# A change to a kernel

A Trainium2 kernel in raw Bass. Each change is traced through the code before it is run; then its result is given, and at the end why.

## The inputs

From the reference program:

~~~python
D_MODEL = 2048
BATCH = 1
SEQ = 128
DEPTH = 1
DEC_BATCH = 1
DEC_SEQ = 512
PAST_LEN = 128
GRID_W = 64
NA_HEADS = 8
NA_HEAD_DIM = 128
NA_WIN_ROWS = 8
NA_WIN_COLS = 16
MLA_HEADS = 8
MLA_NOPE_DIM = 128
MLA_ROPE_DIM = 64
MLA_V_DIM = 128
Q_LORA = 512
KV_LORA = 512
NA_WIDTH = NA_HEADS * NA_HEAD_DIM
MLA_WIDTH = MLA_HEADS * MLA_V_DIM
MIX_WIDTH = NA_WIDTH + MLA_WIDTH
IN_COLS = 3 * NA_WIDTH + Q_LORA + KV_LORA + MLA_ROPE_DIM
D_FF = -(-8 * D_MODEL // (3 * 256)) * 256
ROPE_THETA = 10000.0
LN_EPS = 1e-5
RMS_EPS = 1e-6
ALPHA = (2.0 * DEPTH) ** 0.25
BETA = (8.0 * DEPTH) ** -0.25
Q_BLOCK = 128
NA_SCALE = NA_HEAD_DIM ** -0.5
MLA_SCALE = (MLA_NOPE_DIM + MLA_ROPE_DIM) ** -0.5
kernel_name = "hybrid_natten_mla_dit_step"
_drawn_inputs = setup_inputs
def setup_inputs(seed: int = 0) -> dict:
    key = jax.random.key(seed)
    ks = jax.random.split(key, 32)
    nrm = lambda k, shape, s: jax.random.normal(k, shape, jnp.float32) * s
    return {
        "x_prompt": nrm(ks[0], (BATCH, SEQ, D_MODEL), 1.0),
        "x_sample": nrm(ks[1], (DEC_BATCH, DEC_SEQ, D_MODEL), 1.0),
        "cache_na_k": nrm(ks[2], (DEC_BATCH, DEPTH, PAST_LEN, NA_HEADS, NA_HEAD_DIM), 1.0),
        "cache_na_v": nrm(ks[3], (DEC_BATCH, DEPTH, PAST_LEN, NA_HEADS, NA_HEAD_DIM), 1.0),
        "cache_mla_ckv": nrm(ks[4], (DEC_BATCH, DEPTH, PAST_LEN, KV_LORA), 1.0),
        "cache_mla_krope": nrm(ks[5], (DEC_BATCH, DEPTH, PAST_LEN, MLA_ROPE_DIM), 1.0),
        "c": nrm(ks[6], (DEC_BATCH, D_MODEL), 1.0),
        "c_ctx": nrm(ks[7], (D_MODEL,), 1.0),
        "w_mod": nrm(ks[8], (DEPTH, D_MODEL, 6 * D_MODEL), 0.5 * D_MODEL ** -0.5),
        "b_mod": nrm(ks[9], (DEPTH, 6 * D_MODEL), 0.02),
        "w_in": nrm(ks[10], (DEPTH, D_MODEL, IN_COLS), D_MODEL ** -0.5),
        "q_a_norm": 1.0 + nrm(ks[11], (DEPTH, Q_LORA), 0.02),
        "kv_a_norm": 1.0 + nrm(ks[12], (DEPTH, KV_LORA), 0.02),
        "w_q_b": nrm(ks[13], (DEPTH, Q_LORA, MLA_HEADS * (MLA_NOPE_DIM + MLA_ROPE_DIM)), Q_LORA ** -0.5),
        "w_kv_b": nrm(ks[14], (DEPTH, KV_LORA, MLA_HEADS * (MLA_NOPE_DIM + MLA_V_DIM)), KV_LORA ** -0.5),
        "na_rpb": nrm(ks[15], (DEPTH, NA_HEADS, 2 * NA_WIN_ROWS - 1, 2 * NA_WIN_COLS - 1), 0.1),
        "w_o": nrm(ks[16], (DEPTH, MIX_WIDTH, D_MODEL), BETA * MIX_WIDTH ** -0.5),
        "ln1_g": 1.0 + nrm(ks[17], (DEPTH, D_MODEL), 0.02),
        "ln1_b": nrm(ks[18], (DEPTH, D_MODEL), 0.02),
        "w_gu": nrm(ks[19], (DEPTH, D_MODEL, 2 * D_FF), D_MODEL ** -0.5),
        "w_down": nrm(ks[20], (DEPTH, D_FF, D_MODEL), BETA * D_FF ** -0.5),
        "ln2_g": 1.0 + nrm(ks[21], (DEPTH, D_MODEL), 0.02),
        "ln2_b": nrm(ks[22], (DEPTH, D_MODEL), 0.02),
    }
def setup_inputs(seed=0):
    import zlib
    import numpy as np
    out = dict(_drawn_inputs(seed))
    spreads = {}
    factors = {'cache_na_k': 8.0,
     'cache_na_v': 7.28,
     'cache_mla_ckv': 8.0,
     'cache_mla_krope': 8.0,
     'q_a_norm': 8.0,
     'kv_a_norm': 2.909,
     'w_q_b': 4.693,
     'na_rpb': 64.0,
     'ln1_g': 7.555,
     'ln1_b': 7.64,
     'ln2_g': 7.684,
     'ln2_b': 7.808}
    for name, (base, spread) in spreads.items():
        noise = np.random.default_rng([zlib.crc32(name.encode()), seed]).standard_normal(out[name].shape)
        drawn = base * np.exp(spread * noise) if base else spread * noise
        out[name] = __import__('jax').numpy.asarray(drawn.astype(out[name].dtype))
    for name, factor in factors.items():
        out[name] = (out[name] * factor).astype(out[name].dtype)
    return out
~~~

## The kernel

This version passes the check below. Parts that the changes do not touch are left out, as marked.

~~~python
import concourse.bass as bass
from concourse import mybir
from contextlib import ExitStack
P = 128
D = 2048
KD = D // P
LAT = 512
CTX = 128
T = LAT + CTX
TT = T // P
LT = LAT // P
HT = T // 2
NH = 8
GRID = 64
WR, WC = 8, 16
RPB = (2 * WR - 1) * (2 * WC - 1)
LORA = 512
KL = LORA // P
ROPE = 64
# ... lines 20 to 35 left out
B_KR = B_QL + 8
B_QR = B_KR + 1
B_VM = B_QR + 2
B_HEAD = B_VM + 4
B_WO = B_HEAD + NH
B_END = B_WO + 4 * 8
# ... lines 42 to 48 stand in the diff
    if b < 8:
        return [16 + b]
# ... lines 51 to 81 left out
    earlier = [folds(v) for v in FOLDED[:FOLDED.index(u)] if u < 9 and MOD_BUF[v] == MOD_BUF[u]]
    return max(earlier, default=0)
# ... lines 84 to 101 left out
TOK_BANKS = [0, 1, 2, 3, 7]
# ... lines 103 to 108 left out
COLS = GRID // LT
class Chain:
    def __init__(self, engine, sem):
        self.engine, self.sem, self.n, self.i, self.per = engine, sem, 0, None, 0
    def link(self, ins):
        ins.then_inc(self.sem, 1)
        self.n += 1
        self.engine.wait_ge(self.sem, self.n if self.i is None else self.i * self.per + self.n)
# ... lines 117 to 130 left out
def build(nc, wstream, xT, xtok, cond, bmod, rpb, kcT, vc, ckvcT, krcT, lncol, lnrow, latg, bcol, rope, cap, ident, sel,
# ... lines 132 to 135 left out
    PAD = GRID - WC
    rpbpad = nc.dram_tensor("rpbpad", (PAD + NH * RPB + PAD,), f32, kind="Internal").ap()
    tbl = nc.dram_tensor("tbl", (NH, COLS, 2 * WR - 1, 3 * COLS), f32, kind="Internal").ap()
# ... lines 139 to 143 left out
    with ctx:
        def sb(name, shape, dt=f32, scope=ctx):
            return scope.enter_context(nc.sbuf_tensor(name, shape, dt))
        def sem(name):
            return ctx.enter_context(nc.semaphore(name))
# ... lines 149 to 153 left out
        idt = sb("idt", [P, P])
# ... lines 155 to 157 left out
        stat = sb("stat", [P, TT, 4, 6])
# ... lines 159 to 168 left out
        conds = sb("conds", [P, 2, KD, 2], f32, wsc)
# ... lines 170 to 173 left out
        mcol = sb("mcol", [P, 2, 32], f32, wsc)
        mod1 = sb("mod1", [P, 2 * KD, 2], f32, wsc)
# ... lines 176 to 182 stand in the diff
        nq = ExitStack()
        qT = sb("qT", [P, T], f32, nq)
        kT = sb("kT", [P, KEYS], f32, nq)
        nq.close()
        qh = sb("qh", [P, T], f32r, att)
# ... lines 188 to 197 stand in the diff
        mx = sb("mx", [P, 3, 4], f32, att)
        rs = sb("rs", [P, 3, 4], f32, att)
        s1 = ExitStack()
# ... lines 201 to 211 stand in the diff
        ckvh = sb("ckvh", [P, KL, KEYS], f32r, s2)
        ckvl = sb("ckvl", [P, KL, KEYS], f32r, s2)
        qlh = sb("qlh", [P, KL, T], f32r, s2)
        qll = sb("qll", [P, KL, T], f32r, s2)
# ... lines 216 to 281 left out
        kvl = acc[:, 0:TT * LORA].rearrange("p (t c) -> p t c", t=TT)
        ql = acc[:, TT * LORA:2 * TT * LORA].rearrange("p (t c) -> p t c", t=TT)
# ... lines 284 to 295 left out
        krf = pb[:, 0, :]
# ... lines 297 to 299 left out
        xs = acc[:, :].rearrange("p (t c) -> p t c", t=TT)
# ... lines 301 to 309 left out
        banks = ctx.enter_context(nc.psum_tensor("banks", [P, 8, 512], f32))
        ps = [banks[:, i, :] for i in range(8)]
        def pair(a, n):
            return banks[:, a:a + 2, 0:n]
        def halves(x):
# ... lines 315 to 322 stand in the diff
        used = sem("used")
        act_own = sem("act_own")
        dve_own = sem("dve_own")
        consts_in = sem("consts_in")
# ... lines 327 to 330 left out
        cond_ready = sem("cond_ready")
        modrow_ready = sem("modrow_ready")
# ... lines 333 to 340 left out
        unit_set = sem("unit_set")
# ... lines 342 to 368 left out
        lat_evac = sem("lat_evac")
        lat_rt = sem("lat_rt")
        kvl_ready = sem("kvl_ready")
        ql_ready = sem("ql_ready")
# ... lines 373 to 378 left out
        tr_done = sem("tr_done")
        tr_hi = sem("tr_hi")
        tr_lo = sem("tr_lo")
# ... lines 382 to 447 left out
        def mraw(n):
            return mraw6[:, n % 8, :] if n % 8 < 6 else mraw2[:, n % 8 - 6, :]
# ... lines 450 to 475 left out
        def act_of(u, kk):
            hi, lo = [x[:, u, kk * HT:(kk + 1) * HT] for x in (acth, actl)]
# ... lines 478 to 520 left out
        def fslot_free(p):
            return DOWN.index((3, p - 7)) + 1
        def down_row(d):
            c, p = (DOWN + LAST)[d]
            g, kp = divmod(p, 2)
            return B_FF + GROUP * g + 16 + (4 * kp + c if g == NG - 1 else 2 * c + kp)
# ... lines 527 to 533 stand in the diff
        def pair_half(x, n):
            return x.rearrange("p (u h c) -> p u h c", u=2, h=2)[:, :, n, :]
# ... lines 536 to 542 left out
        def _(sp):
            for n in range(64):
                c, b = divmod(n, 8)
                if b == 4:
                    if c >= 3:
                        sp.wait_ge(h_ready, 2 * c - 4)
                    sp.dma_start(xring[:, c % 3], xT[:, 2 * c:2 * c + 2, :]).then_inc(x_in[c % 3], 16)
                if b == 6:
                    if c >= 4:
# ... lines 552 to 558 stand in the diff
                                 wstream[row].rearrange("p (k c) -> p k c", k=2)[:, :, c % 2 * 256:(c % 2 + 1) * 256]
                                 ).then_inc(mod_loaded[n % 8], 16)
            def stream_load(p):
                sp.wait_ge(lo_ready, p - 3)
                sp.dma_start(raw[:, p % 4, :], wstream[stream_row(p)]).then_inc(loaded[p % 4], 16)
            for p in range(B_V + 8, len(ORDER)):
                stream_load(p)
            def gu_load(i, jj):
                for q in range(4):
                    if i is None and jj == 0:
                        sp.wait_ge(lo_ready, max(p for p in range(len(ORDER)) if p % 4 == q) + 1)
                    elif i is None and jj == 1:
                        if q < 3:
                            sp.wait_ge(pw_lo, q + 1)
                        else:
                            sp.wait_ge(plain_done, 1)
                    elif i is None and jj == 2:
                        sp.wait_ge(glo, 2 * (q + 1))
                    elif q == 0:
                        sp.wait_ge(t_ready, at(i, 16, 4 * (jj - PLAIN) - 2))
                    elif q == 2:
                        sp.wait_ge(glo, at(i, 4 * HALF, PIECES + HALF * (jj - PLAIN - 1) + 12))
                    row = B_FF + 4 * jj + q
                    sp.dma_start(raw[:, q, :], wstream[row if i is None else i * GROUP + row]).then_inc(gu_in[q], 16)
# ... lines 583 to 604 left out
            for d in range(N_DOWN + 8):
# ... lines 606 to 609 left out
                else:
                    sp.wait_ge(dlo, d - 3)
                sp.dma_start(raw[:, d % 4, :], wstream[down_row(d)]).then_inc(d_in[d % 4], 16)
# ... lines 613 to 616 left out
            for t in range(LT - 1):
                sp.wait_ge(yp_ready, 2 * t + 2)
                sp.dma_start(y[t], xs[:, t, :]).then_inc(y_out, 16)
            for c in range(4):
                if c == 1:
                    sp.wait_ge(yp_ready, 2 * LT)
                    sp.dma_start(y[LT - 1], xs[:, LT - 1, :]).then_inc(y_out, 16)
                sp.wait_ge(y_ready, c + 1)
                sp.dma_start(y[LT][:, c * 512:(c + 1) * 512], xs[:, LT, c * 512:(c + 1) * 512]).then_inc(y4_out, 16)
            sp.wait_ge(y_out, 16 * LT)
            sp.wait_ge(y4_out, 64)
        @block.gpsimd
        def _(pool):
# ... lines 630 to 636 left out
            def gate_out(g):
                pool.wait_ge(grow_ready, g + 1)
# ... lines 639 to 644 stand in the diff
            pool.wait_ge(mod1_psum, 8)
            for a in range(NH):
                src = bass.AP(tensor=rpbpad.tensor, offset=PAD + a * RPB - 1,
                              ap=[[2 * WC - 1, 2 * WR - 1], [-1, COLS], [1, 3 * COLS]])
                pool.dma_start(tbl[a].rearrange("c m x -> m c x"), src).then_inc(tbl_in, 16)
            pool.wait_ge(tbl_in, 16 * (3 + NH))
            for a in range(NH):
                src = bass.AP(tensor=tbl.tensor, offset=(a * COLS * (2 * WR - 1) + WR - 1) * 3 * COLS,
                              ap=[[(2 * WR - 1) * 3 * COLS, COLS], [-3 * COLS, WR], [1, 3 * P]])
                pool.dma_start(near[a].rearrange("(r c) x -> c r x", r=WR), src).then_inc(tbl_in, 16)
            pool.wait_ge(h_ready, KD)
            pool.memset(PT[:, 1, 3 * P:4 * P], 0.0).then_inc(unit_set, 1)
# ... lines 657 to 664 left out
            pool.dma_start(idt[:, :], ident).then_inc(na_consts_in, 16)
# ... lines 666 to 729 left out
            def residual_in(c):
                cols = slice(c * 512, (c + 1) * 512)
# ... lines 732 to 773 left out
            for c in range(4):
# ... lines 775 to 778 left out
                cols = slice(c * 512, (c + 1) * 512)
                pool.dma_start(gb[:, :, :], lnrow[0:1, 0:2, cols].to_broadcast([P, 2, 512])).then_inc(ln_in, 16)
                pool.dma_start(xs[:, :, cols], x1v[:, :, cols]).then_inc(x1_in, 16)
# ... lines 782 to 790 left out
            for t in range(LT):
                pool.wait_ge(xn_ready, 5 + t + 1)
                nc.gpsimd.tensor_tensor(xs[:, t, :], xs[:, t, :], lng, ALU.mult).then_inc(yp_ready, 1)
                pool.wait_ge(yp_ready, 2 * t + 1)
                nc.gpsimd.tensor_tensor(xs[:, t, :], xs[:, t, :], lnb[:, :], ALU.add).then_inc(yp_ready, 1)
# ... lines 796 to 798 left out
        @block.scalar
# ... lines 800 to 806 stand in the diff
                    act.wait_ge(used, at(i, 4, n - 1))
                if n == B_KR:
                    for half in range(2):
                        ins = nc.scalar.activation(kr_part(n, half)[:, :, 0, :], kr_raw(n, half), ACT.Copy)
                    ins.then_inc(hi_ready, 1)
                else:
# ... lines 813 to 828 stand in the diff
                if k >= 3:
                    act.wait_ge(h_ready, k - 2)
                for dst, src, c in ((by_column(pb[:, k % 3, 0:LAT], True), by_column(x_of(k)[:, 0:LAT], False), 0),
                                    (pb[:, k % 3, LAT:T], x_of(k)[:, LAT:T], 1)):
                    ins = nc.scalar.activation(dst, src, ACT.Identity, scale=mod1[:, KD + k, c:c + 1],
                                               bias=mod1[:, k, c:c + 1])
                own.link(ins)
            def h_high(k):
                if k % 2 == 0:
                    act.wait_ge(h_scaled, k // 2 + 1)
# ... lines 839 to 846 stand in the diff
                    if b == 2:
# ... lines 848 to 850 left out
                    if b == 5:
                        split(None, B_V + c - 1)
# ... lines 853 to 856 left out
            for b in range(6, 16):
                if b % 8 == 7:
                    c = b // 8
                    for t, bank in enumerate(TOK_BANKS):
# ... lines 861 to 864 left out
                        nc.scalar.activation(vall[:, dst, c * 512:(c + 1) * 512], ps[bank][:, :],
                                             ACT.Copy).then_inc(v_evac, 1)
# ... lines 867 to 930 left out
            def copy_chunk(dst, c):
                for t, bank in enumerate(TOK_BANKS):
# ... lines 933 to 936 left out
                    nc.scalar.activation(dst[:, t, :], ps[bank][:, :], ACT.Copy).then_inc(lat_evac, 1)
            def norm_chunk(dst, c):
                for t in range(TT):
                    if t == 0:
                        act.wait_ge(lat_evac, c * TT + TT)
                    own.link(nc.scalar.activation(sq, dst[:, t, :], ACT.Square, accum_out=small[:, t:t + 1]))
                if c:
                    act.wait_ge(kvl_ready, 1)
                nc.scalar.activation(small[:, 8:8 + TT], small[:, 0:TT], ACT.Sqrt, scale=1.0 / LORA,
                                     bias=RMS_EPS).then_inc(lat_rt, 1)
            for b in range(17):
                if b == 7:
                    copy_chunk(kvl, 0)
                if b == 15:
                    copy_chunk(ql, 1)
                if b == 16:
                    norm_chunk(ql, 1)
                    act.wait_ge(used, B_KR + 1)
                    for half in range(2):
                        ins = nc.scalar.activation(krf[:, half * HT:(half + 1) * HT], ps[half][:, 0:HT], ACT.Copy)
                    ins.then_inc(krf_evac, 1)
                if B_KVL + b + 2 < B_QR:
                    split(None, B_KVL + b + 2)
                if b < 8:
                    stage(None, NH - 1, b, True)
# ... lines 962 to 975 stand in the diff
                else:
                    dst = qlh[:, :, t * P:(t + 1) * P]
                nc.scalar.activation(dst, src, ACT.Copy).then_inc(tr_hi, 1)
            act.wait_ge(mla_in, 48)
            nc.scalar.activation(krS[:, LAT:LAT + CTX], krs[:, :], ACT.Copy)
            nc.scalar.activation(ckvh[:, :, LAT:LAT + CTX], ckvs[:, :, :], ACT.Copy).then_inc(tr_hi, 1)
            split(None, B_QR + 2)
            for t, bank in enumerate(QR_BANKS):
                tile_done(act, qr_done, 0, t, LT, B_QR + 2)
                if t == 0:
                    act.wait_ge(tr_lo, 2 * TT)
                nc.scalar.activation(ql[:, t, :], ps[bank][:, :], ACT.Copy).then_inc(qr_evac, 1)
            split(None, B_QR + 3)
            act.wait_ge(tr_done, 2 * TT + 1)
            nc.scalar.activation(krS[:, 0:LAT], ps[4][:, :], ACT.Copy)
            nc.scalar.activation(krS[:, LAT + CTX:KEYS], ps[5][:, 0:CTX], ACT.Copy).then_inc(krt_evac, 1)
            for c in range(2):
                split(None, B_VM + 2 * c + 2)
                for t, bank in enumerate(QR_BANKS + [4]):
# ... lines 995 to 997 left out
                    nc.scalar.activation(vm[:, t, c * 512:(c + 1) * 512], ps[bank][:, :], ACT.Copy).then_inc(vm_evac, 1)
# ... lines 999 to 1085 left out
            def plain_silu(j):
                if j:
                    act.wait_ge(gused, PIECES)
                for h in range(2):
                    bank = ps[4 + h] if j else ps[2 * h]
# ... lines 1091 to 1106 left out
            def gu_hi(i, j, h):
                u, half = divmod(h, 2)
# ... lines 1109 to 1120 left out
            def gu_body(i, j):
                first = i is None and j == PLAIN
                for h in range(HALF):
# ... lines 1124 to 1133 left out
                    if h in (5, 7, 9):
                        act.wait_ge(gused, gu_at(i, j, h - 3))
                        e, bank = {5: (j % 2, 0), 7: (2, 2), 9: (3, 3)}[h]
# ... lines 1137 to 1211 left out
        def _(dve):
            V = nc.vector
            own = Chain(dve, dve_own)
            def split(i, n):
                dve.wait_ge(hi_ready, at(i, 4, n + 1))
                if n == B_KR:
                    dve.wait_ge(na_consts_in, 16 * NA_CONSTS)
                    V.tensor_tensor(id2, idt[:, 0:ROPE], idt[:, ROPE:P], ALU.add)
                    for half in range(2):
                        v = kr_part(n, half)
                        ins = V.tensor_tensor(v[:, :, 1, :], kr_raw(n, half), v[:, :, 0, :].bitcast(f32), ALU.subtract)
                    ins.then_inc(lo_ready, 1)
                else:
                    V.tensor_tensor(lo_of(n), raw[:, slot_of("w", n), :], hi_of(n).bitcast(f32),
                                    ALU.subtract).then_inc(lo_ready, 1)
# ... lines 1227 to 1253 left out
            def fold(u):
                dve.wait_ge(lo_ready, POS[("m", 8 * u + 7)] + 1)
                if 4 <= u < 12:
                    out = part[:, u // 4, :].rearrange("p (q u c j) -> p u c j q", q=4, u=4, c=2)[:, u % 4]
                    src = macc_of(u).rearrange("p c (j q i) -> p c j q i", j=4, i=32)
                    out, src = out.rearrange("p c j q -> p (c j) q"), src.rearrange("p c j q i -> p (c j) q i")
                else:
                    out = part[:, 0, :].rearrange("p (c u b) -> p u c b", c=2, u=4)[:, u % 4]
                    src = macc_of(u).rearrange("p c (b i) -> p c b i", i=32)
                V.tensor_reduce(out, src, AX.X, ALU.add, apply_transpose=True).then_inc(folded, 1)
            def gate_band(g):
                dve.wait_ge(msum, (1, 4)[g])
                dve.wait_ge(brow_in, 32 * (g + 1))
                V.tensor_tensor(gband[:, :], ps[4][:, 0:32], gband[:, :], ALU.add).then_inc(grow_ready, 1)
            dve.wait_ge(cond_exp, 1)
# ... lines 1269 to 1280 stand in the diff
            def shift_scale(c):
# ... lines 1282 to 1284 left out
                k = slice(2 * c, 2 * c + 2)
                V.tensor_tensor(mod1[:, k, :], psum1[:, k, :], bc[:, k, :], ALU.add)
                k = slice(KD + 2 * c, KD + 2 * c + 2)
                own.link(V.scalar_tensor_tensor(out=mod1[:, k, :], in0=psum1[:, k, :], scalar=1.0, in1=bc[:, k, :],
                                                op0=ALU.add, op1=ALU.add))
            def h_even(k):
# ... lines 1291 to 1293 left out
                for dst, src, c in ((by_column(pb[:, k % 3, 0:LAT], True), by_column(x_of(k)[:, 0:LAT], False), 0),
                                    (pb[:, k % 3, LAT:T], x_of(k)[:, LAT:T], 1)):
                    ins = V.tensor_scalar(dst, src, mod1[:, KD + k, c:c + 1], mod1[:, k, c:c + 1], ALU.mult, ALU.add)
                ins.then_inc(h_scaled, 1)
            def h_low(k):
                dve.wait_ge(h_hi, k + 1)
# ... lines 1300 to 1307 stand in the diff
                        h_even(2 * c - 2)
                    if b == 4:
                        h_low(2 * c - 2)
                    if b == 5:
                        split(None, B_V + c - 1)
# ... lines 1313 to 1381 left out
            def both(x, nh):
# ... lines 1383 to 1398 left out
            for b in range(17):
                if B_KVL + b + 2 < B_QR:
                    split(None, B_KVL + b + 2)
# ... lines 1402 to 1406 left out
                if b == 9:
                    norm_chunk(kvl, 0, kvl_ready)
# ... lines 1409 to 1426 stand in the diff
                own.link(rotate(krr[:, t, :], kr[:, t, :], krr[:, LT, 0:ROPE], t, 1))
            V.tensor_copy(twice(krr[:, LT, :], 1), both(kr[:, LT, :], 1)).then_inc(kr_ready, 1)
            dve.wait_ge(tr_hi, 2 * TT + 1)
            V.tensor_tensor(ckvl[:, :, LAT:LAT + CTX], ckvs[:, :, :], ckvh[:, :, LAT:LAT + CTX].bitcast(f32),
                            ALU.subtract).then_inc(tr_lo, 1)
            split(None, B_QR + 2)
            def rotary_low(t):
                for half in range(2):
                    dve.wait_ge(qrt_evac, 2 * t + half + 1)
                    q = qrS[ROPE:P, 4 * half:4 * half + 4, t * P:(t + 1) * P]
                    V.tensor_tensor(q, ps[5 + half][ROPE:P, :].rearrange("p (h q) -> p h q", h=4), q.bitcast(f32),
                                    ALU.subtract).then_inc(qrt_lo, 1)
            for t in range(TT):
                dve.wait_ge(qr_evac, t + 1)
                if t < LT:
                    if t:
                        dve.wait_ge(qr_roped, t)
                    rotate(qrd(t), ql[:, t, :], sq, t, NH).then_inc(qr_roped, 1)
                else:
                    rotary_low(0)
                    V.tensor_copy(twice(qrd(t), NH), both(ql[:, t, :], NH)).then_inc(qr_roped, 1)
# ... lines 1448 to 1506 left out
            def plain_low(x):
                dve.wait_ge(pw_hi, x + 1)
                V.tensor_tensor(pwl[x], raw[:, x, :], pwh[x].bitcast(f32), ALU.subtract).then_inc(pw_lo, 1)
            def mod2_parts():
# ... lines 1511 to 1516 left out
                cols = lambda x: mcol[:, x, :].rearrange("p (u c j) -> p u c j", u=4, c=2)
# ... lines 1518 to 1526 left out
                own.link(V.tensor_tensor(bsc, mod2[:, KD:2 * KD, :], lb, ALU.mult))
                own.link(V.tensor_tensor(mod2[:, 0:KD, :], mod2[:, 0:KD, :], bsc, ALU.add))
                V.tensor_tensor(mod2[:, KD:2 * KD, :], mod2[:, KD:2 * KD, :], lg, ALU.mult).then_inc(mod2_ready, 1)
            for b in range(32):
                if b < 7:
                    for k in (range(4) if b == 0 else range(2 * b + 2, 2 * b + 4)):
# ... lines 1533 to 1538 stand in the diff
                    dve.wait_ge(xs_in, 16 * (c + 1))
                    if c == 0:
                        dve.wait_ge(gate_in, 48)
                    for t, bank in enumerate(TOK_BANKS):
                        tile_done(dve, wo_done, c * LT, t, LT, B_WO + 8 * c + 8)
                        V.tensor_tensor(tmp[:, t % 2, 0:512], ps[bank][:, :], gate[:, t // LT, cols],
# ... lines 1545 to 1547 left out
                        if c < 3 or t < LT:
                            wo_sum(c, t)
# ... lines 1550 to 1561 stand in the diff
                if b < 3:
                    fold(9 + b)
                if b == 2:
# ... lines 1565 to 1573 stand in the diff
                if n < KD:
                    ins = V.tensor_scalar(a[:, 0:3 * P], o[:, 0:3 * P], mod2[:, KD + k, 0:1], mod2[:, k, 0:1],
# ... lines 1576 to 1581 left out
            def a_low(n):
                h = n // KD
                hi, lo = plain_act(n)
                dve.wait_ge(a_hi, n + 1)
                V.tensor_tensor(lo, staged(n)[:, h * HT:(h + 1) * HT], hi.bitcast(f32), ALU.subtract).then_inc(a_ready, 1)
            def plain_f(j):
                dve.wait_ge(silu_done, j + 1)
                for h in range(2):
                    v, bank = fst[:, j, h * HT:(h + 1) * HT], ps[6 + h] if j else ps[2 * h + 1]
                    ins = V.tensor_tensor(v, v, bank[:, 0:HT], ALU.mult)
                ins.then_inc(f_ready, 1)
            def piece_low(q):
                x, u = divmod(q, 2)
                dve.wait_ge(ghi, q + 1)
                V.tensor_tensor(ring(ringl, q % 4), gu[:, 4 * x:4 * x + 4, u, :], ring(ringh, q % 4).bitcast(f32),
                                ALU.subtract).then_inc(glo, 1)
# ... lines 1598 to 1613 left out
            def gu_lo(i, j, h):
                u, half = divmod(h, 2)
# ... lines 1616 to 1724 left out
            def d_split(d):
                dve.wait_ge(dhi, d + 1)
                hi, lo = dw(d)
# ... lines 1728 to 1737 left out
            def evac(m, t, c):
                cols = slice(c * 512, (c + 1) * 512)
# ... lines 1740 to 1801 left out
            for c in range(4):
                cols = slice(c * 512, (c + 1) * 512)
# ... lines 1804 to 1809 left out
        def _(pe):
            mm = nc.tensor.matmul
# ... lines 1812 to 1817 left out
            def quarter_sums(group, bank, last):
                pe.wait_ge(folded, folds(last))
                mm(ps[bank][:, 0:32], part[:, group, :], fold4[:, :], start=True, stop=True).then_inc(msum, 1)
# ... lines 1821 to 1832 left out
            def feat_block(n, bh, bl, k0, first, last, before=None, after=None, widths=(HT, HT), banks=(0, 1, 2, 3), b2=None,
                           outs=range(4)):
                for o in outs:
                    if before:
                        before(o)
                    half, w = o % 2, widths[o // 2]
                    xh, xl = (bh, bl) if o < 2 or b2 is None else b2
                    for kk in range(4):
                        c = slice(kk * 256 + o // 2 * P, kk * 256 + o // 2 * P + P)
                        m = slice(half * w, (half + 1) * w)
                        ins = mm3(ps[banks[o]][:, 0:w], hi_of(n)[:, c], lo_of(n)[:, c], xh[:, k0 + kk, m],
                                  xl[:, k0 + kk, m], first and kk == 0, last and kk == 3)
# ... lines 1845 to 1860 stand in the diff
                    pe.wait_ge(consts_in, 16 * CONSTS)
# ... lines 1862 to 1868 stand in the diff
                    arrived(None, B_V + b)
                    pe.wait_ge(h_ready, 2 * b + 2)
                o, bank = slice(t * P, (t + 1) * P), TOK_BANKS[t]
                for kk in range(2):
                    w = slice(kk * 512, (kk + 1) * 512)
                    ins = mm3(ps[bank][:, :], hh[:, 2 * b + kk, o], hl[:, 2 * b + kk, o], hi_of(B_V + b)[:, w],
                              lo_of(B_V + b)[:, w], b == 0 and kk == 0, b == 7 and kk == 1)
                if t == TT - 1:
                    ins.then_inc(used, 1)
# ... lines 1878 to 1892 stand in the diff
                value_tile(6, t)
            for t in range(TT):
                value_tile(7, t)
            for b in range(8):
                n = B_V + 8 + b
                arrived(None, n)
                tok_block(n, hh, hl, 2 * b, b == 0, b == 7, TOK_BANKS,
                          before=(lambda t: pe.wait_ge(v_evac, t + 1)) if b == 0 else None,
# ... lines 1901 to 1907 stand in the diff
                def scores():
                    if s < 5:
# ... lines 1910 to 1929 left out
                        if not na:
                            if s < LT:
                                mla_scores(ps[bk][:, 0:HT], slice(0, HT))
                                mla_scores(ps[bk + 1][:, 0:HT], slice(HT, T)).then_inc(scores_ready, 1)
# ... lines 1934 to 1967 left out
                if s == 7:
# ... lines 1969 to 1981 left out
                    mm(ps[bk + 1][:, 0:CTX], vh[:, 5, :], PTc[:, :], start=True, stop=True).then_inc(pv_ready, 1)
            def na_iter(i, stages):
                for g in range(4):
# ... lines 1985 to 1998 left out
                    feat_block(n, hh, hl, 4 * g, g == 0, g == 3, before=before, outs=(2, 3)).then_inc(used, 1)
# ... lines 2000 to 2003 left out
            pe.wait_ge(na_consts_in, 16 * NA_CONSTS)
# ... lines 2005 to 2010 stand in the diff
                if b < 16:
# ... lines 2012 to 2017 left out
                    elif q == 0:
                        before = lambda t: pe.wait_ge(lat_evac, t + 1)
                    ins = tok_block(n, hh, hl, 2 * q, q == 0, q == 7, TOK_BANKS, before=before,
                                    after=(lambda t, ins: ins.then_inc(lat_done, 1)) if q == 7 else None)
                    ins.then_inc(used, 1)
                else:
                    for half in range(2):
                        pe.wait_ge(lat_evac, TT + half + 1)
                        m = slice(half * HT, (half + 1) * HT)
                        for k in range(KD):
                            both = (lo_of(n) if k >= KD // 2 else hi_of(n))[:, k % (KD // 2) * P:(k % (KD // 2) + 1) * P]
# ... lines 2029 to 2034 stand in the diff
                        ins = mm(ps[4][:, t * ROPE:(t + 1) * ROPE], krf[:, t * P:(t + 1) * P], id2, start=True, stop=True)
# ... lines 2036 to 2051 stand in the diff
                tok_block(n, qlh, qll, 2 * q, q == 0, q == 1, QR_BANKS,
                          before=(lambda t: pe.wait_ge(tr_lo, TT + t + 1)) if q == 0 else None,
# ... lines 2054 to 2059 left out
            ins.then_inc(tr_done, 1)
# ... lines 2061 to 2069 left out
            for c in range(2):
                for q in range(2):
# ... lines 2072 to 2074 left out
                    if not c and not q:
                        pe.wait_ge(mla_in, 48)
                        pe.wait_ge(tr_lo, 2 * TT + 1)
# ... lines 2078 to 2245 left out
            def gu_body(i, j):
                for h in range(HALF):
                    u, half = divmod(h, 2)
# ... lines 2249 to 2273 left out
            def down_part(m, d, p, t, first, last):
                hi, lo = dw(d)
# ... lines 2276 to 2373 left out
def _constants(np):
    f32 = np.float32
    half = ROPE // 2
# ... lines 2377 to 2389 left out
    sel = np.zeros((5, 2 + 2 * P), f32)
    for r, (a, b) in enumerate([(1, 0), (0, 1), (1, 0), (0, 1), (1, 1)]):
        sel[r, 0], sel[r, 1] = a, b
# ... lines 2393 to 2401 left out
    ins = [nc.dram_tensor("in_" + n, arrays[n].shape, mybir.dt.float32, kind="ExternalInput").ap() for n in _NAMES]
# ... lines 2403 to 2409 left out
~~~

## The check

Each version is built for the chip and then run in the instruction-level simulator with its race detector on. The run must end, and the outputs must be finite and agree with the reference within bounds. A version can fail by a data race, a semaphore race, a deadlock, NaN or inf, wrong values, a read of memory that it has not written, or a refusal by the build. The simulator fills memory that was never written with NaN and refuses most reads of bytes that still belong to an earlier tile.

## Change 1, to the kernel above

~~~diff
--- before.py
+++ after.py
@@ -42,7 +42,6 @@
 B_FF = W_ROW + B_END + 128
 V_MODS = [0] * 6 + [1] * 2 + [2] * 6 + [1] * 2
 WO_MODS = [0 if b < 4 or b > 27 or b in (6, 7, 14, 15, 22, 23) else 1 if b in (4, 5, 8, 16) else 2 for b in range(32)]
-WO_FOLDS = {14: [12], 22: [13], 28: [14, 15]}
 MOD_BUF = [0, 1, 2, 3, 2, 3, 0, 1, 0, 2, 3, 1, 0, 1, 2, 3]
 FOLDED = [0, 1, 4, 5, 6, 7, 2, 3, 8, 9, 10, 11, 12, 13, 14, 15]
 def lat_mods(b):
@@ -176,7 +175,7 @@
         att = ExitStack()
         matt = ExitStack()
         mraw2 = sb("mraw2", [P, 2, 1024], f32, matt)
-        selt = sb("selt", [5, 2 + 2 * P], f32, matt)
+        selt = sb("selt", [P, 2], f32, matt)
         matt.close()
         ropet = sb("ropet", [P, 2, LT, ROPE], f32, att)
         kst = sb("kst", [P, P], f32, att)
@@ -188,10 +187,6 @@
         kh = sb("kh", [P, KEYS], f32r, att)
         vh = sb("vh", [P, 6, P], f32, att)
         pb = sb("pb", [P, 3, T], f32, att)
-        matt2 = ExitStack()
-        sb("mhi_to_384", [P, 32], f32, matt2)
-        mhi = sb("mhi", [P, 3, 1024], f32r, matt2)
-        matt2.close()
         PT = sb("PT", [P, 5, LAT], f32, att)
         PTc = sb("PTc", [P, P], f32, att)
         ost = sb("ost", [P, T], f32, att)
@@ -201,11 +196,10 @@
         hh = sb("hh", [P, KD, T], f32r, s1)
         hl = sb("hl", [P, KD, T], f32r, s1)
         s1m = ExitStack()
-        mlo = sb("mlo", [P, 3, 1024], f32r, s1m)
-        modrow = sb("modrow", [4, 2, 512], f32, s1m)
+        modrow = sb("modrow", [P, 2, 512], f32, s1m)
         s1m.close()
         macc1 = sb("macc1", [P, 4, 2, 512], f32, s1)
-        condw = sb("condw", [P, KD, 4], f32r, s1)
+        condw = sb("condw", [P, KD, 32], f32, s1)
         condf = sb("condf", [P, KD, 2], f32, s1)
         s1.close()
         s2 = ExitStack()
@@ -315,8 +309,6 @@
             return x.rearrange("p (b c) -> p b c", b=2)
         mod_loaded = [sem(f"mod_loaded{i}") for i in range(8)]
         loaded = [sem(f"loaded{i}") for i in range(4)]
-        mod_hi = sem("mod_hi")
-        mod_lo = sem("mod_lo")
         mod_used = sem("mod_used")
         hi_ready = sem("hi_ready")
         lo_ready = sem("lo_ready")
@@ -527,7 +519,7 @@
         def down_bank(m):
             return ps[(m + 4) % 8]
         MOD_BANKS = [4, 5]
-        CONSTS = 1
+        CONSTS = 4
         NA_CONSTS = 10 + 5 * WR
         def by_column(x, w):
             return x.rearrange("p (j r c) -> p r j c", j=LT, r=WR) if w else x.rearrange("p (r j c) -> p r j c", r=WR, j=LT)
@@ -552,7 +544,7 @@
                         sp.wait_ge(lo_ready, c - 3)
                     sp.dma_start(raw[:, c % 4, :], wstream[stream_row(c)]).then_inc(loaded[c % 4], 16)
                 if n >= 8:
-                    sp.wait_ge(mod_lo, n - 7)
+                    sp.wait_ge(mod_used, (n - 8) // 2 + 1)
                 for u in range(2):
                     row = 32 * u + 8 * (c // 2) + b
                     sp.dma_start(mraw(n).rearrange("p (k u c) -> p k u c", k=2, u=2)[:, :, u, :],
@@ -639,6 +631,11 @@
                 for c in range(2):
                     pool.dma_start(modg[c, g * D:(g + 1) * D].rearrange("(p i) -> p i", i=32),
                                    gband[64 * c:64 * c + 64, :]).then_inc(grow_out, 16)
+            pool.memset(condw[:, :, :], 0.0).then_inc(unit_set, 1)
+            pool.memset(selt[:, :], 0.0).then_inc(unit_set, 1)
+            pool.wait_ge(unit_set, 2)
+            for j in range(4):
+                pool.dma_start(selt[32 * j:32 * j + 2, :], sel[0:2, 0:2]).then_inc(consts_in, 16)
             for lo, n, src in ((0, PAD, 0), (PAD, NH * RPB, 0), (PAD + NH * RPB, PAD, 0)):
                 pool.dma_start(rpbpad[lo:lo + n], rpb[src:src + n]).then_inc(tbl_in, 16)
             pool.wait_ge(tbl_in, 16 * 3)
@@ -800,7 +797,6 @@
         def _(act):
             own = Chain(act, act_own)
             act.dma_start(condf[:, :, :], cond).then_inc(cond_in, 16)
-            act.dma_start(selt[:, :], sel).then_inc(consts_in, 16)
             def split(i, n):
                 act.wait_ge(loaded[slot_of("w", n)], at(i, 32, in_count("w", n)))
                 if i is not None or n >= B_V + 2:
@@ -813,16 +809,11 @@
                     nc.scalar.activation(hi_of(n), raw[:, slot_of("w", n), :], ACT.Copy).then_inc(hi_ready, 1)
             act.wait_ge(cond_in, 16)
             nc.scalar.activation(conds[:, 0], condf[:, :, :], ACT.Exp, scale=-1.0).then_inc(cond_exp, 1)
-            def mod_split(n):
-                act.wait_ge(mod_loaded[n % 8], 32 * (n // 8 + 1))
-                if n >= 3:
-                    act.wait_ge(mod_used, n - 2)
-                nc.scalar.activation(mhi[:, n % 3, :], mraw(n), ACT.Copy).then_inc(mod_hi, 1)
             def mod_row(c):
-                act.wait_ge(mod_used, 8 * c + 8)
+                act.wait_ge(mod_used, 4 * c + 4)
                 if c >= 2:
                     act.wait_ge(mod1_psum, c - 1)
-                nc.scalar.activation(modrow[:, c % 2, :], ps[MOD_BANKS[c % 2]][0:4, :], ACT.Copy).then_inc(modrow_ready, 1)
+                nc.scalar.activation(modrow[:, c % 2, :], ps[MOD_BANKS[c % 2]][:, :], ACT.Copy).then_inc(modrow_ready, 1)
             def h_odd(k):
                 act.wait_ge(h_scaled, k // 2 + 1)
                 act.wait_ge(x_in[k // 2 % 3], 16 * (k // 6 + 1))
@@ -839,8 +830,6 @@
                 nc.scalar.activation(hh[:, k, :], pb[:, k % 3, :], ACT.Copy).then_inc(h_hi, 1)
             for m in range(72):
                 c, b = divmod(m, 8)
-                if c < 8:
-                    mod_split(m)
                 if m == 3:
                     act.dma_start(bcols[:, :], bcol).then_inc(cond_in, 16)
                 if c:
@@ -962,14 +951,15 @@
                 if b == 8:
                     norm_chunk(kvl, 0)
             split(None, B_QR)
-            split(None, B_QR + 1)
             act.wait_ge(krf_turned, 1)
             nc.scalar.activation(kr, ps[4][:, 0:TT * ROPE].rearrange("p (t c) -> p t c", t=TT),
                                  ACT.Copy).then_inc(kr_evac, 1)
             for j in range(2 * TT):
                 t = j % TT
+                if j == TT:
+                    split(None, B_QR + 1)
                 act.wait_ge(tr_done, j + 1)
-                src = ps[j % 4][:, :].rearrange("p (k q) -> p k q", k=KL)
+                src = ps[(j + 2) % 4][:, :].rearrange("p (k q) -> p k q", k=KL)
                 if j < TT:
                     o = t if t < LT else LT + 1
                     dst = ckvh[:, :, o * P:(o + 1) * P]
@@ -1269,12 +1259,8 @@
             own.link(V.tensor_scalar(conds[:, 0], conds[:, 0], 1.0, None, ALU.add))
             own.link(V.reciprocal(conds[:, 0], conds[:, 0]))
             own.link(V.tensor_tensor(conds[:, 1], conds[:, 0], condf[:, :, :], ALU.mult))
-            own.link(V.tensor_copy(condw[:, :, 0:2], conds[:, 1]))
-            V.tensor_tensor(condw[:, :, 2:4], conds[:, 1], condw[:, :, 0:2].bitcast(f32),
-                            ALU.subtract).then_inc(cond_ready, 1)
-            def mod_split(n):
-                dve.wait_ge(mod_hi, n + 1)
-                V.tensor_tensor(mlo[:, n % 3, :], mraw(n), mhi[:, n % 3, :].bitcast(f32), ALU.subtract).then_inc(mod_lo, 1)
+            dve.wait_ge(unit_set, 2)
+            V.tensor_copy(condw[:, :, 0:2], conds[:, 1]).then_inc(cond_ready, 1)
             psum1 = ps[6][:, 0:4 * KD].rearrange("p (k c) -> p k c", c=2)
             bc = bcols[:, :].unsqueeze(2).to_broadcast([P, 2 * KD, 2])
             bc2 = bcols2[:, :].unsqueeze(2).to_broadcast([P, 2 * KD, 2])
@@ -1300,8 +1286,6 @@
                 V.tensor_tensor(hl[:, k, :], pb[:, k % 3, :], hh[:, k, :].bitcast(f32), ALU.subtract).then_inc(h_ready, 1)
             for m in range(72):
                 c, b = divmod(m, 8)
-                if c < 8:
-                    mod_split(m)
                 if c:
                     if b == 2:
                         shift_scale(c - 1)
@@ -1409,18 +1393,19 @@
                 if b == 7:
                     fold(2)
             norm_chunk(ql, 1, ql_ready)
-            split(None, B_QR)
-            split(None, B_QR + 1)
             for j in range(2 * TT):
                 t = j % TT
+                if j == TT:
+                    split(None, B_QR)
                 dve.wait_ge(tr_hi, j + 1)
-                src = ps[j % 4][:, :].rearrange("p (k q) -> p k q", k=KL)
+                src = ps[(j + 2) % 4][:, :].rearrange("p (k q) -> p k q", k=KL)
                 if j < TT:
                     o = t if t < LT else LT + 1
                     h_, l_ = ckvh[:, :, o * P:(o + 1) * P], ckvl[:, :, o * P:(o + 1) * P]
                 else:
                     h_, l_ = qlh[:, :, t * P:(t + 1) * P], qll[:, :, t * P:(t + 1) * P]
                 V.tensor_tensor(l_, src, h_.bitcast(f32), ALU.subtract).then_inc(tr_lo, 1)
+            split(None, B_QR + 1)
             dve.wait_ge(kr_evac, 1)
             dve.wait_ge(na_consts_in, 16 * NA_CONSTS)
             for t in range(LT):
@@ -1533,6 +1518,7 @@
                         o_part(k)
                 if b == 31:
                     plain_low(0)
+                    gate_band(1)
                 if b % 8 == 7:
                     c = b // 8
                     cols = slice(c * 512, (c + 1) * 512)
@@ -1550,12 +1536,12 @@
                         if c == 3 and t < LT:
                             own.link(V.bn_stats(stat[:, t, c, :], xs[:, t, cols]))
                             stats(t)
-                    if c < 3:
-                        for t in range(TT):
-                            ins = V.bn_stats(stat[:, t, c, :], xs[:, t, cols])
-                        own.link(ins)
                 if b < 30:
                     split(None, B_WO + b + 2)
+                if b in (7, 15, 23):
+                    for t in range(TT):
+                        ins = V.bn_stats(stat[:, t, c, :], xs[:, t, cols])
+                    own.link(ins)
                 m = 96 + sum(WO_MODS[:b])
                 for x in range(WO_MODS[b]):
                     gemv(None, m + x)
@@ -1565,9 +1551,9 @@
                     gate_band(0)
                 if b == 5:
                     mod2_parts()
-                for u in WO_FOLDS.get(b, ()):
-                    fold(u)
-            gate_band(1)
+                if b == 28:
+                    for u in range(12, 16):
+                        fold(u)
             def a_part(n):
                 dve.wait_ge(xt_ready, n + 1)
                 k, a, o = n % KD, staged(n), turned(n)
@@ -1845,16 +1831,16 @@
                     if after and o != outs[-1]:
                         after(o, ins)
                 return ins
-            def mod_block(n):
+            def mod_pair(n):
                 c, b = divmod(n, 8)
-                pe.wait_ge(mod_lo, n + 1)
                 if b == 0 and c >= 2:
                     pe.wait_ge(modrow_ready, c - 1)
-                bank, hi, lo = MOD_BANKS[c % 2], mhi[:, n % 3, :], mlo[:, n % 3, :]
-                for kk in range(2):
-                    w = slice(kk * 512, (kk + 1) * 512)
-                    mm(ps[bank][0:4, :], condw[:, 2 * b + kk, :], hi[:, w], start=(b == 0 and kk == 0), stop=False)
-                    ins = mm(ps[bank][0:4, :], condw[:, 2 * b + kk, :], lo[:, w], start=False, stop=(b == 7 and kk == 1))
+                for x in range(2):
+                    pe.wait_ge(mod_loaded[(n + x) % 8], 32 * (c + 1))
+                    for kk in range(2):
+                        j = 32 * (2 * x + kk)
+                        ins = mm(ps[MOD_BANKS[c % 2]][j:j + 32, :], condw[:, 2 * (b + x) + kk, :],
+                                 mraw(n + x)[:, kk * 512:(kk + 1) * 512], start=(b == 0), stop=(b == 6))
                 ins.then_inc(mod_used, 1)
             def turn_rows(c):
                 if c == 0:
@@ -1862,7 +1848,7 @@
                 pe.wait_ge(modrow_ready, c + 1)
                 for j in range(4):
                     o = 4 * c + 2 * (j % 2) + j // 2 * 2 * KD
-                    ins = mm(ps[6][:, o:o + 2], modrow[:, c % 2, j * P:(j + 1) * P], selt[0:4, 0:2], start=True, stop=True)
+                    ins = mm(ps[6][:, o:o + 2], modrow[:, c % 2, j * P:(j + 1) * P], selt[:, :], start=True, stop=True)
                 ins.then_inc(mod1_psum, 1)
             def value_tile(b, t):
                 if t == 0:
@@ -1878,15 +1864,15 @@
                 elif b == 7:
                     ins.then_inc(v_done, 1)
             pe.wait_ge(cond_ready, 1)
-            for n in range(64):
+            for n in range(0, 64, 2):
                 c, b = divmod(n, 8)
                 if c >= 2 and b == 0:
                     value_tile(c - 2, 0)
-                mod_block(n)
+                mod_pair(n)
                 if c and b == 0:
                     turn_rows(c - 1)
-                if c >= 2 and b in (1, 3, 4, 6):
-                    value_tile(c - 2, 1 + (1, 3, 4, 6).index(b))
+                if c >= 2:
+                    value_tile(c - 2, 1 + b // 2)
             value_tile(6, 0)
             turn_rows(7)
             for t in range(1, TT):
@@ -1901,7 +1887,7 @@
                           after=(lambda t, ins: ins.then_inc(v_done, 1)) if b == 7 else None
                           ).then_inc(used, 1)
                 if b == 5:
-                    pe.wait_ge(unit_set, 1)
+                    pe.wait_ge(unit_set, 3)
             def stage(i, a, s, na, kcached=None, h=None, only=None):
                 A = lambda c: at(i, 5, 5 * a + c)
                 one = (lambda c: a + c if i is None else i + a + c)
@@ -2005,6 +1991,15 @@
             na_iter(None, False)
             with pe.Fori(1, NH) as i:
                 na_iter(i, True)
+            def turn_latent(j):
+                t = j % TT
+                src = kvl if j < TT else ql
+                pe.wait_ge(kvl_ready if j < TT else ql_ready, t + 1)
+                if j >= 4:
+                    pe.wait_ge(tr_lo, j - 3)
+                for k in range(KL):
+                    ins = nc.tensor.transpose(ps[(j + 2) % 4][:, k * P:(k + 1) * P], src[:, t, k * P:(k + 1) * P], idt[:, :])
+                ins.then_inc(tr_done, 1)
             for b in range(17):
                 n = B_KVL + b
                 arrived(None, n)
@@ -2029,6 +2024,9 @@
                             mm(ps[half][:, 0:HT], both, hh[:, k, m], start=(k == 0), stop=False)
                             ins = mm(ps[half][:, 0:HT], both, hl[:, k, m], start=False, stop=(k == KD - 1))
                     ins.then_inc(used, 1)
+                    pe.wait_ge(lat_evac, 2 * TT)
+                    turn_latent(0)
+                    turn_latent(1)
                     pe.wait_ge(krf_evac, 1)
                     pe.wait_ge(o_evac, NH)
                     for t in range(TT):
@@ -2036,16 +2034,8 @@
                     ins.then_inc(krf_turned, 1)
                 if b < 8:
                     stage(None, NH - 1, b, True, kct[:, NH - 1, :])
-            pe.wait_ge(lat_evac, 2 * TT)
-            for j in range(2 * TT):
-                t = j % TT
-                src = kvl if j < TT else ql
-                pe.wait_ge(kvl_ready if j < TT else ql_ready, t + 1)
-                if j >= 4:
-                    pe.wait_ge(tr_lo, j - 3)
-                for k in range(KL):
-                    ins = nc.tensor.transpose(ps[j % 4][:, k * P:(k + 1) * P], src[:, t, k * P:(k + 1) * P], idt[:, :])
-                ins.then_inc(tr_done, 1)
+            for j in range(2, 2 * TT):
+                turn_latent(j)
             for q in range(2):
                 n = B_QR + q
                 arrived(None, n)
~~~

### Trace

1. The diff in order.
- `WO_FOLDS` goes.
- `selt` becomes `[P, 2]`; `mhi` and `mlo` go; `modrow` becomes `[P, 2, 512]`; `condw` becomes f32 `[P, KD, 32]`.
- `mod_hi` and `mod_lo` go; `CONSTS = 4`.
- SP's mod loads wait on `mod_used`.
- Pool zeroes `condw` and `selt`, then loads `selt` with four DMAs.
- ACT and DVE lose `mod_split`; `mod_row` copies 128 partitions.
- The latent transposes move from bank `j % 4` to `(j + 2) % 4`, with j = 0 and 1 hoisted into block 16; the splits of B_QR and B_QR+1 move.
- In the WO loop, `gate_band(1)`, the `bn_stats` and folds 12 and 13 move.
- PE gets `mod_pair`, and `unit_set` 1 becomes 3.

2. Is `mod_pair` arithmetically the old product? For n = 0 the four matmuls write partitions 0:32, 32:64, 64:96 and 96:128 of bank 4, using `condw` rows 0 to 3. Each has `start=(b == 0)` and `stop=(b == 6)`. The Trainium skill's PSUM page says that `first_mm` clears bits per bank and 32-partition quadrant, so four starts in one bank do not disturb each other. Pairs 2, 4 and 6 accumulate. Columns 2 to 31 of `condw` are zero, so rows 32j and 32j+1 hold the partial sums. `selt` carries the 2x2 identity at rows 32j, so `turn_rows` adds the four partials. Starts 0/32/64/96 are legal column tiles.

3. Who writes the new operands? Pool's memsets raise `unit_set` to 2; Pool waits for 2 before the four DMAs, and PE waits `consts_in` 64. DVE waits `unit_set` 2 before `tensor_copy(condw[:, :, 0:2], ...)`, and PE waits `cond_ready`. The third increment, the PT memset, follows Pool's `h_ready` KD wait, so it cannot satisfy the wait for 2 early. PE's later wait for 3 counts it. All bytes read are written.

4. Does the mod ring hold? Load n = 8 waits `mod_used` 1, which is pair 0 (n = 0, 1). Load 9 waits (1)//2+1 = 1, the same pair. Load 63 waits 55//2+1 = 28, the pair 54, 55. PE waits `mod_loaded` 32(c+1), two DMAs per turn. `mod_row(c)` waits 4c+4: four pairs per chunk. Chunk 2 on bank 4 waits `modrow_ready` 1. These counts close.

5. Does `modrow` now meet `macc1`? `modrow` moves from bytes 12288 to 16383 of that 16 KiB range to bytes 0 to 4095, which is buffer 0. The gemv writes begin after the h phase, and `turn_rows(7)` raises `mod1_psum` to 8 only after its reads. `shift_scale(7)` must use that product, though its wait is among left-out lines; the same order protected index 3 before. `condw` grows by 1792 bytes while `selt` shrinks; the full total cannot be formed.

6. Do the value tiles keep order and progress? For c >= 2: tile 0 precedes pair b = 0, then tiles 1, 2, 3 and 4 follow b = 0, 2, 4 and 6. Chunk c needs stream row c-2, which SP issued at chunk c-2, and `h_ready` 2c-2, which follows `turn_rows(c-2)` at chunk c-1. No cycle shows.

7. Are the two hoisted transposes safe? j = 0 uses bank 2 and j = 1 bank 3, while the key rotary product sits in banks 0 and 1. `pe.wait_ge(lat_evac, 2 * TT)` covers the evacuation of 2 and 3. j = 2 and 3 use banks 0 and 1 after `krf_evac`. j = 4 returns to bank 2 with `tr_lo` 1, which is j = 0's low pass. Inside the loop the rotation is sound.

8. Do the moved splits hang? ACT splits B_QR before the loop and B_QR+1 at j = 5, where `used` has already counted the B_KR block. DVE splits B_QR at j = 5 and B_QR+1 after the loop. PE asks for them only after issuing all ten transposes. No cycle.

9. What follows the loop on the same banks? `tok_block(n, qlh, qll, ..., QR_BANKS, before=(lambda t: pe.wait_ge(tr_lo, TT + t + 1)))`. Tile t starts once j <= 5+t has been read. The list is left out, but printed lines constrain it. ACT's `for t, bank in enumerate(QR_BANKS + [4])` gives vm its six tiles, so QR_BANKS has five banks without 4. `rotary_low` uses `ps[5 + half]`, banks 5 and 6, in the neighbouring stretch. That leaves 0, 1, 2, 3 and 7 as the natural set.

10. Which order did the old rotation allow? Old last users were bank 2 at j = 6, 3 at j = 7, 0 at j = 8 and 1 at j = 9. With waits covering j <= 5+t, bank 2 needs t >= 1, bank 3 t >= 2, bank 0 t >= 3 and bank 1 t = 4. A passing kernel on that set has exactly 7, 2, 3, 0, 1.

11. Under the new rotation the last users are bank 0 at j = 6, 1 at j = 7, 2 at j = 8 and 3 at j = 9. Tile t = 1 then starts bank 2 after `tr_lo` 7, which covers j = 6 only. ACT's copy and DVE's subtract of j = 8 read bank 2 and end at `tr_lo` 9. Tile t = 2 starts bank 3 with `tr_lo` 8, while j = 9 needs 10. Does `arrived(None, B_QR)` close it? DVE's split of B_QR comes at j = 5, before j = 8. It does not. The PSUM page calls a TensorE write against such a reader in one bank and quadrant a collision.

12. The WO moves: folds 12 to 15 write `part[:, 0]` in their old order, after the last gemv. The `bn_stats` still follow the same `wo_sum` calls. `gate_band(1)` at b = 31 waits `msum` 4; its PE producer is left out, a small remaining hang risk.

13. The forecast is a data race between the first QR block's writes to banks 2 and 3 and the ACT/DVE reads of transposes 8 and 9. The unprinted list keeps it short of certain: a list drawing on banks 5 and 6 could escape. Everything in the modulation path closes.

Verdict before the run: it fails with a data race (chance of passing: 30 in 100).

### Result

The version failed with a data race.

~~~text
PsumBankConflict: PSUM bank conflict (core 0): PE WRITE(banks) and the earlier Activation READ(banks) both use PSUM bank 2, partitions 0-31, and nothing orders them: the earlier instruction is Activation instruction #339 and engine PE is only synchronized with Activation instructions through #337.
Prior Instruction I-1900 : ACT Activation wait:S[tr_done]>=9 out=[dt.float32r@qlh_set+384:[[2560, 128], [640, 4], [1, 128]]] in=[dt.float32@banks_set+1024:[[4096, 128], [1, 512]], 0, 1, 0] func=ActivationFunctionType.Copy  update:S[tr_hi]++1
Current Instruction I-8556 :  PE Matmult wait:S[tr_lo]>=7 out=[dt.float32@banks_set+1024:[[4096, 128], [1, 512]]] in=[dt.float32r@whi_set+1024:[[2048, 128], [1, 512]], dt.float32r@qlh_set+128:[[2560, 128], [1, 128]]] start_tensor_calc=True stop_tensor_calc=False tile_size=(128, 128) tile_position=(0, 0) 
~~~

## Trying a fix

Step 11 found it. Bank 2 is `banks_set+1024`; instruction #339, with `tr_done` 9, is the high copy of j = 8, and the Matmult waiting for `tr_lo` 7 is tile t = 1. Repair: count 9 there, 10 at t = 2, keeping the new rotation.

~~~diff
--- before.py
+++ after.py
@@ -2041,5 +2041,5 @@
                 arrived(None, n)
                 tok_block(n, qlh, qll, 2 * q, q == 0, q == 1, QR_BANKS,
-                          before=(lambda t: pe.wait_ge(tr_lo, TT + t + 1)) if q == 0 else None,
+                          before=(lambda t: pe.wait_ge(tr_lo, min(TT + t + (3 if t else 1), 2 * TT))) if q == 0 else None,
                           after=(lambda t, ins: ins.then_inc(qr_done, 1)) if q else None
                           ).then_inc(used, 1)
~~~

The counts become 6, 9, 10, 10 and 10. Each still covers its `qlh` and `qll` tile, and from t = 2 every transpose bank is drained. No new cycle arises: PE has issued all ten transposes, and the ten low passes need only splits whose inputs precede this block. The cap avoids the context pass. The main risk is a later hidden fault, above all `gate_band(1)` at b = 31, whose `msum` producer is unprinted. Chance of passing: 72 in 100.

The patched version passed the check.

The pass bears out the two longer waits together, though the one for bank 3 was not tried apart from the other, and it shows that the `gate_band(1)` risk does not fail this check; the patched version was not run on a chip. The patch cures the fault and keeps the whole change. Tiles 1 and 2 now wait for two more low passes than before. Tile 3's count of 10 is one above what its own operands need, but it holds nothing back, since PE issues in order and has already waited for 10 at tile 2. No other printed place needs mending.

## Why change 1 failed

The rule comes from the message: two engines' accesses to the same partitions of one PSUM bank must be ordered. By the PSUM page the unit is the bank and the 32-partition quadrant. Before the change the last transpose read from bank 2 was j = 6, which the wait of tile 1 already covered; after it the last is j = 8, which that wait does not cover.

A chip could be harmed: the PSUM page describes wrong reads and an error when TensorE writes a bank and quadrant another engine is reading. Whether the two accesses would overlap in time on a chip was not tried.

The trace in hindsight. Step 11 decided it, naming the very pair reported. Steps 9 and 10 rested on the left-out QR_BANKS list, deduced as "exactly 7, 2, 3, 0, 1"; the message confirms bank 2 for t = 1, and the remaining entries stay inferred. Bank 3 at t = 2 against j = 9 follows the same arithmetic but was not reported. The patched version keeps the `gate_band(1)` move and the modulation path, so the simulator settles the step 12 hang doubt and the step 5 doubt about `shift_scale(7)` for this check.

To carry over. When a change rotates which PSUM bank each item of a loop uses, recompute the last reader of every bank and compare it with the semaphore count that the next block on those banks waits for.
